# A change to a kernel

A Trainium2 kernel in Tile for eight cores. Each change is traced through the code before it is run; then its result is given, and at the end why.

## The inputs

From the reference program:

~~~python
D_MODEL = 1024
BATCH = 1
SEQ = 1024
DEPTH = 1
GRID_W = 64
CTX_LEN = 256
HEAD_DIM = 64
A_HEADS = 8
A_KV_HEADS = 2
A_GROUPS = A_HEADS // A_KV_HEADS
B_HEADS = 8
B_KV_HEADS = 2
B_GROUPS = B_HEADS // B_KV_HEADS
WINDOW = 128
BLOCK = 128
ROPE_THETA = 10000.0
D_FF = 2816
CONV_WIDTH = 3
LN_EPS = 1e-5
QK_EPS = 1e-6
N_MOD = 6
DEEPNORM_ALPHA = (2.0 * DEPTH) ** 0.25
DEEPNORM_BETA = (8.0 * DEPTH) ** -0.25
OFF_QA = 0
OFF_KA = OFF_QA + A_HEADS * HEAD_DIM
OFF_VA = OFF_KA + A_KV_HEADS * HEAD_DIM
OFF_QB = OFF_VA + A_KV_HEADS * HEAD_DIM
OFF_KB = OFF_QB + B_HEADS * HEAD_DIM
OFF_VB = OFF_KB + B_KV_HEADS * HEAD_DIM
OFF_GA = OFF_VB + B_KV_HEADS * HEAD_DIM
OFF_GB = OFF_GA + D_MODEL
IN_COLS = OFF_GB + D_MODEL
kernel_name = "hybrid_window_axial_gqa_convffn_dit_layer"
_drawn_inputs = setup_float32
def setup_float32(seed: int = 0) -> dict:
    key = jax.random.key(0)
    ks = jax.random.split(key, 24)
    f32 = jnp.float32
    def normal(k, shape, scale):
        return jax.random.normal(k, shape, f32) * scale
    L = DEPTH
    return {
        "x": normal(ks[0], (BATCH, SEQ, D_MODEL), 1.0),
        "c": normal(ks[1], (BATCH, D_MODEL), 1.0),
        "ctx": normal(ks[2], (BATCH, CTX_LEN, D_MODEL), 1.0),
        "c_ctx": normal(ks[3], (D_MODEL,), 1.0),
        "w_mod": normal(ks[4], (L, D_MODEL, N_MOD * D_MODEL), 0.5 * D_MODEL ** -0.5),
        "b_mod": normal(ks[5], (L, N_MOD * D_MODEL), 0.02),
        "w_in": normal(ks[6], (L, D_MODEL, IN_COLS), D_MODEL ** -0.5),
        "b_in": normal(ks[7], (L, IN_COLS), 0.02),
        "attn_sink": normal(ks[8], (L, A_HEADS), 0.5),
        "q_norm_g": 1.0 + normal(ks[9], (L, HEAD_DIM), 0.05),
        "k_norm_g": 1.0 + normal(ks[10], (L, HEAD_DIM), 0.05),
        "w_branch_a": normal(ks[11], (L, A_HEADS * HEAD_DIM, D_MODEL), (A_HEADS * HEAD_DIM) ** -0.5),
        "w_branch_b": normal(ks[12], (L, B_HEADS * HEAD_DIM, D_MODEL), (B_HEADS * HEAD_DIM) ** -0.5),
        "w_out": normal(ks[13], (L, D_MODEL, D_MODEL), DEEPNORM_BETA * D_MODEL ** -0.5),
        "ln1_g": 1.0 + normal(ks[14], (L, D_MODEL), 0.05),
        "ln1_b": normal(ks[15], (L, D_MODEL), 0.02),
        "w_up": normal(ks[16], (L, D_MODEL, 2 * D_FF), D_MODEL ** -0.5),
        "conv_w": normal(ks[17], (L, CONV_WIDTH, 2 * D_FF), CONV_WIDTH ** -0.5),
        "conv_b": normal(ks[18], (L, 2 * D_FF), 0.02),
        "w_down": normal(ks[19], (L, D_FF, D_MODEL), DEEPNORM_BETA * D_FF ** -0.5),
        "ln2_g": 1.0 + normal(ks[20], (L, D_MODEL), 0.05),
        "ln2_b": normal(ks[21], (L, D_MODEL), 0.02),
    }
def setup_float32(seed=0):
    import zlib
    import numpy as np
    out = dict(_drawn_inputs(seed))
    spreads = {}
    factors = {'ctx': 8.0,
     'c_ctx': 4.175,
     'b_mod': 6.204,
     'b_in': 8.0,
     'attn_sink': 8.0,
     'q_norm_g': 8.0,
     'k_norm_g': 8.0,
     'w_branch_a': 3.036,
     'ln1_b': 2.857,
     'conv_b': 8.0,
     'ln2_b': 2.756}
    for name, (base, spread) in spreads.items():
        noise = np.random.default_rng([zlib.crc32(name.encode()), seed]).standard_normal(out[name].shape)
        drawn = base * np.exp(spread * noise) if base else spread * noise
        out[name] = jnp.asarray(drawn.astype(out[name].dtype))
    for name, factor in factors.items():
        out[name] = (out[name] * factor).astype(out[name].dtype)
    return out
def setup_inputs():
    return {k: jnp.asarray(v).astype(jnp.bfloat16) for k, v in setup_float32(0).items()}
~~~

## The kernel

This version passes the check below.

~~~python
from contextlib import ExitStack
import ml_dtypes
import numpy as np
import concourse.bass as bass
import concourse.tile as tile
from concourse import mybir
F32 = mybir.dt.float32
F16 = mybir.dt.float16
BF16 = mybir.dt.bfloat16
ACT = mybir.ActivationFunctionType
ALU = mybir.AluOpType
AX = mybir.AxisListType
NC = 8
P = 128
D = 1024
KT = 8
FF = 2816
NFF = FF // P
CX = 32
NT = P + CX
ALPHA = 2.0 ** 0.25
LN_EPS = 1e-5
QK_EPS = 1e-6
NEG = -1.0e30
VO, CK, CV, SLOT = 256, 386, 450, 482
WIN = 386
DEPTH = 4
ALLCORES = ("core_a", "core_b", "hbm")
def input_shard_spec():
    return {
        "x": (None, ALLCORES, None),
        "ctx": (None, ALLCORES, None),
        "c": (None, ALLCORES),
        "c_ctx": (ALLCORES,),
        "w_mod": (None, ALLCORES, None),
    }
def _tables():
    pos = np.arange(1024)
    inv = 10000.0 ** (-np.arange(16, dtype=np.float64) / 16)
    d = np.arange(P) % 64
    ang = np.where(d[:, None] < 32, (pos // 64)[None, :], (pos % 64)[None, :]) * inv[d % 16][:, None]
    cos = np.cos(ang).astype(np.float16).reshape(P, NC, P).transpose(1, 0, 2)
    sin = np.sin(ang).astype(np.float16).reshape(P, NC, P).transpose(1, 0, 2)
    sel = np.zeros((NC, P, 2, NC), np.float16)
    for c in range(NC):
        if c > 0:
            sel[c, :, 1, c - 1] = 1
        if c < NC - 1:
            sel[c, :, 0, c + 1] = 1
    rope = np.concatenate([cos, sin, sel.reshape(NC, P, 2 * NC)], axis=2)
    i = np.arange(P)
    prev = np.where(i[None, :] >= i[:, None], 0.0, NEG)
    nxt = np.where(i[None, :] <= i[:, None], 0.0, NEG)
    full = np.full((P, P), NEG)
    masks = np.zeros((NC, P, 4, P), ml_dtypes.bfloat16)
    for c in range(NC):
        pm = prev if c > 0 else full
        nm = nxt if c < NC - 1 else full
        masks[c, :, 0], masks[c, :, 1], masks[c, :, 2], masks[c, :, 3] = pm, nm, pm.T, nm.T
    eye = np.eye(P)
    rot = np.zeros((P, P))
    for m in range(P):
        if m % 32 < 16:
            rot[m + 16, m] = -1.0
        else:
            rot[m - 16, m] = 1.0
    blk = (i[:, None] // 64 == i[None, :] // 64) / 64.0
    cst = np.concatenate([eye, -eye, rot, blk], axis=1).astype(np.float16)
    return rope.reshape(NC * P, -1), masks.reshape(NC * P, 4 * P), cst
def kernel(tc, ins, outs):
    nc = tc.nc
    pid = nc.partition_id()
    with tc.manual_schedule():
        _layer(tc, ins, outs[0], pid)
def _layer(tc, ins, out, pid):
    nc = tc.nc
    groups = [list(range(NC))]
    rope_np, mask_np, cst_np = _tables()
    rope_d = nc.inline_tensor(rope_np, name="rope_tab")
    mask_d = nc.inline_tensor(mask_np, name="mask_tab")
    cst_d = nc.inline_tensor(cst_np, name="cst_tab")
    x, ctx = ins["x"][0], ins["ctx"][0]
    w_mod, w_in = ins["w_mod"][0], ins["w_in"][0]
    w_up, w_down = ins["w_up"][0], ins["w_down"][0]
    def kp(ap):
        return ap.rearrange("(k p) c -> p k c", p=P)
    with ExitStack() as es:
        cp = es.enter_context(tc.sbuf_pool(name="cp", bufs=1))
        wp = es.enter_context(tc.sbuf_pool(name="wp", bufs=1))
        up = es.enter_context(tc.sbuf_pool(name="up", bufs=4))
        ap_ = es.enter_context(tc.sbuf_pool(name="ap", bufs=1))
        tp = es.enter_context(tc.sbuf_pool(name="tp", bufs=2))
        ps = es.enter_context(tc.psum_pool(name="ps", bufs=3))
        def st(shape=(P, 512), dt=F32):
            return ps.tile(list(shape), dt, name="st")
        def ob(shape=(P, 512), dt=F32):
            return ps.tile(list(shape), dt, name="ob", bufs=2)
        def mb_(shape=(P, 512), dt=F32):
            return ps.tile(list(shape), dt, name="mb")
        def order(inst, earlier, sync=False):
            for e_ in earlier:
                cls = mybir.DependencyClass.Sync if sync else mybir.DependencyClass.NoSync
                tc.add_manual_dep(inst.ins, e_.ins.name,
                                  mybir.DependencyInfo(cls, mybir.DependencyReason.DATA), reason="issue order")
            return inst
        SP, AQ = nc.sync, nc.scalar
        bulk = []
        def load(dst, src):
            i_ = SP.dma_start(out=dst, in_=src)
            if len(bulk) >= DEPTH:
                order(i_, [bulk[-DEPTH]], sync=True)
            bulk.append(i_)
            return i_
        class Gather:
            def __init__(self, *dsts):
                self.dsts, self.n = dsts, 0
                self.cm = tc.collective(replica_groups=groups, shared_outs=list(dsts), sems=len(dsts))
                self.cc = self.cm.__enter__()
            def send(self, dst, src):
                sem = self.cc.sems[self.n]
                inc = self.cc.remote_dma_broadcast_einops(dst, src, remote_sem=sem, repeat="R p f -> S p R f")
                self.cc.wait_inc(sem, inc, acquire=[self.dsts[self.n]])
                self.n += 1
                if self.n == len(self.dsts):
                    self.cm.__exit__(None, None, None)
        mall = cp.tile([P, NC, 32], F32, name="mall")
        ga = Gather(mall[:])
        cc2 = cp.tile([P, 2], BF16, name="cc2")
        AQ.dma_start(out=cc2[:, 0:1], in_=ins["c"].rearrange("o p -> p o"))
        AQ.dma_start(out=cc2[:, 1:2], in_=ins["c_ctx"].rearrange("(p o) -> p o", o=1))
        wm1 = up.tile([P, 2048], BF16, name="wup")
        for h in range(2):
            load(wm1[:, h * 1024:(h + 1) * 1024], w_mod[:, h * 1024:(h + 1) * 1024])
        cst = cp.tile([P, 4 * P], F16, name="cst")
        AQ.dma_start(out=cst[:], in_=cst_d[:, :])
        i16, ni16, rotm = cst[:, 0:P], cst[:, P:2 * P], cst[:, 2 * P:3 * P]
        rowsb = cp.tile([48, P], BF16, name="rowsb")
        AQ.dma_start(out=rowsb[:], in_=ins["b_mod"][0].rearrange("(k p) -> k p", p=P))
        xn = ap_.tile([P, D], BF16, name="xn")
        load(xn[:], x[:, :])
        cn = ap_.tile([CX, D], BF16, name="cn")
        load(cn[:], ctx[:, :])
        rows2 = cp.tile([54, P], BF16, name="rows2")
        b_in = ins["b_in"]
        SP.dma_start(out=rows2[0:28, :], in_=b_in[0].rearrange("(k p) -> k p", p=P))
        for r0, n_ in ((44, "q_norm_g"), (45, "k_norm_g")):
            SP.dma_start(out=rows2[r0:r0 + 1, :].rearrange("o (j d) -> o j d", j=2),
                         in_=ins[n_][:, :].unsqueeze(1).broadcast_to([1, 2, 64]))
        wkv = up.tile([P, KT, 2, 256], BF16, name="wup")
        wa = wp.tile([P, KT, 2, 512], BF16, name="wA")
        load(wkv[:, :, 1, :], kp(w_in)[:, :, 1280:1536])
        load(wkv[:, :, 0, :], kp(w_in)[:, :, 512:768])
        rope = cp.tile([P, 2 * P + 16], F16, name="rope")
        SP.dma_start(out=rope[:], in_=rope_d[bass.ds(pid * P, P), :])
        vb = cp.tile([P, 2, P], BF16, name="vb")
        SP.dma_start(out=vb[:, 0, :], in_=b_in[:, 640:768].broadcast_to([P, P]))
        SP.dma_start(out=vb[:, 1, :], in_=b_in[:, 1408:1536].broadcast_to([P, P]))
        for br, c0 in ((0, 768), (1, 0)):
            for h in range(2):
                load(wa[:, h * 4:(h + 1) * 4, br, :], kp(w_in)[:, h * 4:(h + 1) * 4, c0:c0 + 512])
        wg = wp.tile([P, KT, 2048], BF16, name="wB")
        def load_gate(h):
            return load(wg[:, :, h * 256:(h + 1) * 256], kp(w_in)[:, :, 1536 + h * 256:1792 + h * 256])
        ksrc = [ap_.tile([P, SLOT], F16, name="ksrc%d" % br) for br in range(2)]
        kall2 = ap_.tile([P, 2, NC, SLOT], F16, name="kall")
        kall = [kall2[:, br] for br in range(2)]
        vctx = ap_.tile([P, 2, 4, 65], F16, name="vctx")
        qall = ap_.tile([P, 2, 2, 4, P], F16, name="qall")
        mz = ap_.tile([P, 16, 65], F16, name="mz")
        vs = []
        for br in range(2):
            nc.vector.memset(ksrc[br][:], 0.0)
            for b_, n_ in ((0, P), (CK, CX)):
                nc.vector.memset(ksrc[br][64:65, b_:b_ + n_], 1.0)
                nc.vector.memset(ksrc[br][0:1, b_ + n_:b_ + 2 * n_], 1.0)
            vs.append(ksrc[br][:, VO:CK].rearrange("p (h c) -> p h c", c=65))
            nc.vector.memset(vs[br][:, :, 64:65], 1.0)
        nc.vector.memset(qall[:], 0.0)
        nc.vector.memset(mz[:], 0.0)
        epsq = cp.tile([P, 1], F32, name="epsq")
        nc.vector.memset(epsq[:], QK_EPS)
        epsz = cp.tile([P, 1], F32, name="epsz")
        nc.vector.memset(epsz[:], LN_EPS / ALPHA ** 2)
        epsl = cp.tile([P, 1], F32, name="epsl")
        nc.vector.memset(epsl[:], LN_EPS)
        onD = cp.tile([P, P], BF16, name="onD")
        nc.vector.memset(onD[:], 1.0 / D)
        nc.vector.memset(vctx[:, :, :, 64:65], 1.0)
        qa = [[qall[:, br, g] for g in range(2)] for br in range(2)]
        ib = cp.tile([P, P], BF16, name="ib")
        nc.gpsimd.tensor_copy(ib[:], i16)
        def warm(n, tile_, rhs):
            for _ in range(n):
                nc.tensor.matmul(tile_, onD[:], rhs, start=True, stop=True)
        nc.scalar.preload_act_table_set("natural_log_exp_and_others")
        th = cp.tile([P, 2], F32, name="th")
        nc.scalar.activation(th[:], cc2[:], ACT.Exp, scale=-1.0)
        AQ.dma_start(out=rows2[28:36, :], in_=ins["ln1_g"][0].rearrange("(k p) -> k p", p=P))
        AQ.dma_start(out=rows2[36:44, :], in_=ins["ln1_b"][0].rearrange("(k p) -> k p", p=P))
        for r0, c0 in ((46, 768), (50, 0)):
            AQ.dma_start(out=rows2[r0:r0 + 4, :].rearrange("j (g d) -> j g d", g=2),
                         in_=b_in[0, c0:c0 + 512].rearrange("(g j d) -> j g d", g=2, j=4))
        nc.vector.tensor_scalar(th[:], th[:], 1.0, None, ALU.add)
        nc.vector.reciprocal(th[:], th[:])
        sc = cp.tile([P, 2], F16, name="sc")
        nc.vector.tensor_tensor(sc[:], th[:], cc2[:], ALU.mult)
        pm = ob((P, 16, 2))
        for t in range(16):
            nc.tensor.matmul(pm[:, t, :], wm1[:, t * P:(t + 1) * P], sc[:], start=True, stop=True)
        msend = cp.tile([P, 32], F32, name="msend")
        nc.vector.tensor_copy(msend[:], pm[:].rearrange("p t c -> p (t c)"))
        ga.send(mall[:], msend[:])
        ga = Gather(kall[0], kall[1])
        xT = ap_.tile([P, KT, NT], F16, name="xT")
        tx = mb_((P, KT * P), BF16)
        for k in range(KT):
            nc.tensor.transpose(tx[:, k * P:(k + 1) * P], xn[:, k * P:(k + 1) * P], ib[:])
        nc.scalar.copy(xT[:, :, 0:P], tx[:].rearrange("p (k t) -> p k t", k=KT))
        tcx = mb_((P, KT * CX), BF16)
        for k in range(KT):
            nc.tensor.transpose(tcx[:, k * CX:(k + 1) * CX], cn[:, k * P:(k + 1) * P], ib[0:CX, 0:CX])
        nc.vector.tensor_copy(xT[:, :, P:NT], tcx[:].rearrange("p (k t) -> p k t", k=KT))
        tb = st((P, 48), BF16)
        nc.tensor.transpose(tb[:], rowsb[:], ib[0:48, 0:48])
        bmod = cp.tile([P, 48], F32, name="bmod")
        nc.vector.tensor_copy(bmod[:], tb[:])
        for b0 in (8, 32):
            nc.vector.tensor_scalar(bmod[:, b0:b0 + 8], bmod[:, b0:b0 + 8], 1.0, None, ALU.add)
        warm(5, st()[:], mz[:].rearrange("p a b -> p (a b)")[:, 0:512])
        t5 = st((P, 54), BF16)
        nc.tensor.transpose(t5[:], rows2[:], ib[0:54, 0:54])
        mod1 = cp.tile([P, 16, 2], F32, name="mod1")
        nc.vector.tensor_reduce(mod1[:].rearrange("p t c -> p (t c)"), mall[:].rearrange("p r f -> p f r"), AX.X, ALU.add)
        nc.vector.tensor_tensor(mod1[:], mod1[:], bmod[:, 0:16].unsqueeze(2).broadcast_to([P, 16, 2]), ALU.add)
        hT = ap_.tile([P, KT, NT], F16, name="hT")
        hct = tp.tile([P, KT, CX], F32, name="varp", bufs=1)
        nc.gpsimd.tensor_tensor(hct[:], xT[:, :, P:NT], mod1[:, 8:16, 1:2].broadcast_to([P, KT, CX]), ALU.mult)
        nc.gpsimd.tensor_tensor(hT[:, :, P:NT], hct[:], mod1[:, 0:8, 1:2].broadcast_to([P, KT, CX]), ALU.add)
        for k in range(KT):
            if k % 3 == 2:
                nc.scalar.activation(hT[:, k, 0:P], xT[:, k, 0:P], ACT.Identity,
                                     scale=mod1[:, 8 + k, 0:1], bias=mod1[:, k, 0:1])
            else:
                nc.vector.tensor_scalar(hT[:, k, 0:P], xT[:, k, 0:P], mod1[:, 8 + k, 0:1], mod1[:, k, 0:1],
                                        ALU.mult, ALU.add)
        hx = hT[:, :, 0:P]
        hc = hT[:, :, P:NT]
        vec = cp.tile([P, 54], F32, name="vec")
        nc.vector.tensor_copy(vec[:], t5[:])
        bin_, l1g, l1b = vec[:, 0:28], vec[:, 28:36], vec[:, 36:44]
        bq = vec[:, 46:54].rearrange("p (b j) -> p b j", b=2)
        cos, sin = rope[:, 0:P], rope[:, P:2 * P]
        cosg = cp.tile([P, 2, P], F16, name="cosg")
        rotg = cp.tile([P, 2, P], F16, name="rotg")
        def gains(j):
            nc.vector.tensor_scalar(rotg[:, j, :], rotm, vec[:, 44 + j:45 + j], None, ALU.mult)
            nc.vector.tensor_scalar(cosg[:, j, :], cos, vec[:, 44 + j:45 + j], None, ALU.mult)
        gains(1)
        pk = [ob((P, NT)), ob((P, NT))]
        pv, pvc = st((P, 256)), st((P, 2, CX))
        kt = tp.tile([P, 2, NT], F16, name="kt", bufs=1)
        sqk = tp.tile([P, NT], BF16, name="sqq", bufs=1)
        vk = tp.tile([P, NT], F32, name="varp", bufs=1)
        rk = tp.tile([P, NT], F16, name="rstd", bufs=1)
        ka, kb = tp.tile([P, 2, P], F16, name="ra"), tp.tile([P, 2, P], F16, name="rb")
        halves = ((0, slice(0, 64)), (1, slice(64, P)))
        def k_mm(br):
            for k in range(KT):
                nc.tensor.matmul(pk[br][:, 0:P], wkv[:, k, 1 - br, 0:P], hx[:, k, :], start=(k == 0), stop=(k == KT - 1))
            for k in range(KT):
                nc.tensor.matmul(pk[br][:, P:NT], wkv[:, k, 1 - br, 0:P], hc[:, k, :], start=(k == 0), stop=(k == KT - 1))
        def vc_mm(br):
            for k in range(KT):
                nc.tensor.matmul(pvc[:, br, :], wkv[:, k, 1 - br, P:256], hc[:, k, :], start=(k == 0), stop=(k == KT - 1))
        def v_out(br):
            nc.vector.tensor_tensor(vs[br][:, :, 0:64], pv[:, (1 - br) * P:(2 - br) * P].rearrange("p (h c) -> p h c", c=64),
                                    vb[:, 1 - br, :].rearrange("p (h c) -> p h c", c=64), ALU.add)
            b_ = 11 if br == 0 else 5
            nc.scalar.activation(ksrc[br][:, CV:CV + CX], pvc[:, br, :], ACT.Identity, bias=bin_[:, b_:b_ + 1])
        k_mm(0)
        for k in range(KT):
            nc.tensor.matmul(pv[:], hx[:, k, :], wkv[:, k, :, P:256], start=(k == 0), stop=(k == KT - 1))
        nc.vector.tensor_scalar(kt[:, 0, :], pk[0][:], bin_[:, 10:11], None, ALU.add)
        nc.scalar.activation(sqk[:], pk[0][:], ACT.Square, bias=bin_[:, 10:11])
        rpb, ssb, rpa = mb_((P, P)), mb_((P, NT)), mb_((P, P))
        nc.tensor.matmul(rpb[:], rotg[:, 1, :], kt[:, 0, 0:P], start=True, stop=True)
        nc.tensor.matmul(ssb[:], cst[:, 3 * P:4 * P], sqk[:], start=True, stop=True)
        nc.scalar.activation(vk[:], ssb[:], ACT.Ln, bias=epsq[:])
        nc.scalar.activation(rk[:], vk[:], ACT.Exp, scale=-0.5)
        for br in range(2):
            vc_mm(br)
        k_mm(1)
        nc.vector.tensor_tensor(ka[:, 0, :], kt[:, 0, 0:P], cosg[:, 1, :], ALU.mult)
        nc.vector.tensor_tensor(kb[:, 0, :], rpb[:], sin, ALU.mult)
        nc.vector.tensor_tensor(ka[:, 0, :], ka[:, 0, :], kb[:, 0, :], ALU.add)
        v_out(0)
        for g, s in halves:
            nc.vector.tensor_tensor(ksrc[0][s, g * P:(g + 1) * P], ka[s, 0, :], rk[s, 0:P], ALU.mult)
            klast = nc.vector.scalar_tensor_tensor(ksrc[0][s, CK + g * CX:CK + (g + 1) * CX], kt[s, 0, P:NT],
                                                   vec[s, 45:46], rk[s, P:NT], ALU.mult, ALU.mult)
        ga.send(kall[0], ksrc[0][:])
        nc.vector.tensor_scalar(kt[:, 1, :], pk[1][:], bin_[:, 4:5], None, ALU.add)
        nc.tensor.matmul(rpa[:], rotm, kt[:, 1, 0:P], start=True, stop=True)
        nc.vector.tensor_tensor(ka[:, 1, :], kt[:, 1, 0:P], cos, ALU.mult)
        for g, s in halves:
            nc.scalar.copy(ksrc[1][s, CK + g * CX:CK + (g + 1) * CX], kt[s, 1, P:NT])
        v_out(1)
        nc.vector.tensor_tensor(kb[:, 1, :], rpa[:], sin, ALU.mult)
        for g, s in halves:
            nc.vector.tensor_tensor(ksrc[1][s, g * P:(g + 1) * P], ka[s, 1, :], kb[s, 1, :], ALU.add)
        ga.send(kall[1], ksrc[1][:])
        order(load_gate(4), [klast], sync=True)
        for h in (5, 6, 7, 0, 1, 2, 3):
            load_gate(h)
        wm2 = up.tile([P, 4096], BF16, name="wup")
        for h in range(2):
            load(wm2[:, h * 2048:(h + 1) * 2048], w_mod[:, 2048 + h * 2048:4096 + h * 2048])
        mask = cp.tile([P, 4, P], BF16, name="mask")
        SP.dma_start(out=mask[:], in_=mask_d[bass.ds(pid * P, P), :])
        sinkb = cp.tile([P, 8], BF16, name="sinkb")
        SP.dma_start(out=sinkb[:], in_=ins["attn_sink"][:, :].broadcast_to([P, 8]))
        rows3 = cp.tile([P, 2, P], BF16, name="rows3")
        cwr = ins["conv_w"][0].rearrange("t (k p) -> (t k) p", p=P)
        SP.dma_start(out=rows3[0:88, 0, :], in_=cwr[0:88, :])
        SP.dma_start(out=rows3[0:44, 1, :], in_=cwr[88:132, :])
        SP.dma_start(out=rows3[44:88, 1, :], in_=ins["conv_b"][0].rearrange("(k p) -> k p", p=P))
        wba = wp.tile([P, 4, D], BF16, name="wba")
        wbb = wp.tile([P, 4, D], BF16, name="wbb")
        wo = wp.tile([P, KT, D], BF16, name="wo")
        for w_, n_ in ((wbb, "w_branch_b"), (wba, "w_branch_a")):
            for h in range(2):
                load(w_[:, h * 2:h * 2 + 2], kp(ins[n_][0])[:, h * 2:h * 2 + 2])
        for h in range(4):
            load(wo[:, h * 2:h * 2 + 2], kp(ins["w_out"][0])[:, h * 2:h * 2 + 2])
        gains(0)
        hbg = cp.tile([P, 16], F32, name="hbg")
        nc.vector.tensor_scalar(hbg[:], vec[:, 12:28], 0.5, None, ALU.mult)
        f2 = lambda z: z.rearrange("p j t -> p (j t)")
        tg = ap_.tile([P, 16, P], F16, name="tg")
        def gate_mm(dst, m):
            for k in range(KT):
                nc.tensor.matmul(dst, wg[:, k, m * P:(m + 1) * P], hx[:, k, :], start=(k == 0), stop=(k == KT - 1))
        def gate_act(src, m):
            nc.scalar.activation(tg[:, m, :], src, ACT.Tanh, scale=0.5, bias=hbg[:, m:m + 1])
        qts = []
        for br in range(2):
            pq = ob()
            wv = wa[:, :, br, :].rearrange("p k (g j d) -> p k j g d", g=2, j=4)
            for j in range(4):
                for k in range(KT):
                    for g in range(2):
                        nc.tensor.matmul(pq[g * 64:(g + 1) * 64, j * P:(j + 1) * P], wv[:, k, j, g, :], hx[:, k, :],
                                         start=(k == 0), stop=(k == KT - 1))
            qt = tp.tile([P, 512], F16, name="qt")
            for j in range(4):
                nc.scalar.activation(qt[:, j * P:(j + 1) * P], pq[:, j * P:(j + 1) * P], ACT.Identity,
                                     bias=bq[:, br, j:j + 1])
            if br == 0:
                sqq = tp.tile([P, 512], BF16, name="sqq", bufs=1)
                nc.scalar.activation(sqq[:], qt[:], ACT.Square)
            qts.append(qt)
        v3 = lambda z: z.rearrange("p (j t) -> p j t", j=4)
        ssq, rpq = st(), st()
        nc.tensor.matmul(ssq[:], cst[:, 3 * P:4 * P], sqq[:], start=True, stop=True)
        vq = tp.tile([P, 512], F32, name="varp", bufs=1)
        rq = tp.tile([P, 512], F16, name="rstd", bufs=1)
        nc.scalar.activation(vq[:], ssq[:], ACT.Ln, bias=epsq[:])
        rqi = nc.scalar.activation(rq[:], vq[:], ACT.Exp, scale=-0.5)
        nc.scalar.preload_act_table_set("exp_and_others")
        for br in range(2):
            ct, rt = ((cosg[:, 0, :], rotg[:, 0, :]), (cos, rotm))[br]
            if br == 1:
                rpq = st()
            nc.tensor.matmul(rpq[:], rt, qts[br][:], start=True, stop=True)
            a = tp.tile([P, 512], F16, name="ra")
            b = tp.tile([P, 512], F16, name="rb")
            nc.vector.tensor_tensor(v3(a[:]), v3(qts[br][:]), ct.unsqueeze(1).broadcast_to([P, 4, P]), ALU.mult)
            nc.vector.tensor_tensor(v3(b[:]), v3(rpq[:]), sin.unsqueeze(1).broadcast_to([P, 4, P]), ALU.mult)
            if br == 0:
                nc.vector.tensor_tensor(a[:], a[:], b[:], ALU.add)
            for g in range(2):
                s = slice(g * 64, g * 64 + 64)
                if br == 0:
                    nc.vector.tensor_tensor(f2(qa[br][g][s]), a[s, :], rq[s, :], ALU.mult)
                else:
                    nc.vector.tensor_tensor(f2(qa[br][g][s]), a[s, :], b[s, :], ALU.add)
        shp = [P, KT, 2, 256]
        chunks = []
        def load_up(ch, w_):
            for gv in range(2):
                load(w_[:, :, gv, :], kp(w_up)[:, :, gv * FF + ch * 256:gv * FF + (ch + 1) * 256])
            chunks.append(w_)
        load_up(0, up.tile(shp, BF16, name="wup"))
        wu3 = wp.tile([P, 3] + shp[1:], BF16, name="wA")
        for ch in range(1, 4):
            load_up(ch, wu3[:, ch - 1])
        for ch in range(4, 6):
            load_up(ch, up.tile(shp, BF16, name="wup"))
        mall2 = cp.tile([P, NC, 32], F32, name="mall2")
        ga = Gather(mall2[:])
        kwin = ap_.tile([P, 2, WIN], F16, name="kwin")
        for n, off in ((0, 7), (1, 1)):
            nc.gpsimd.dma_start(out=kwin[:, n, :], in_=kall[1][:, bass.ds((pid + off) % 8, 1), 0:WIN])
        kcx = [ap_.tile([P, 3, 2 * P], F16, name="kcx%d" % br) for br in range(2)]
        spread = lambda br: (kcx[br][:].rearrange("p c (r t) -> p c r t", t=CX),
                             kall[br][:, :, CK:SLOT].rearrange("p r (c t) -> p c r t", t=CX))
        nc.scalar.copy(*spread(0))
        nc.gpsimd.tensor_copy(*spread(1))
        mx = cp.tile([P, 8, 3], F32, name="mx")
        oT = ap_.tile([P, 8, P], F16, name="oT")
        on = ap_.tile([P, 2, 8, 64], F16, name="on")
        den = cp.tile([P, 2, 8], F32, name="den")
        sink = cp.tile([P, 8], F32, name="sink")
        sk8 = cp.tile([P, 8], F32, name="sk8")
        def rows(br, g):
            pr = ob((P, 4, P))
            row = 64 if g == 0 else 0
            for j in range(4):
                nc.tensor.matmul(pr[0:65, j, :], mz[:, br * 8 + g * 4 + j, :], ni16, start=True, stop=True)
            nc.scalar.copy(qa[br][g][row:row + 1], pr[row:row + 1])
        def max_b(g):
            q_ = qa[0][g]
            hs = slice(g * 4, g * 4 + 4)
            for j in range(4):
                for h in range(2):
                    pt = mb_()
                    nc.tensor.matmul(pt[:], q_[:, j, :], kall[0][:, h * 4:(h + 1) * 4, g * P:(g + 1) * P], start=True, stop=True)
                    nc.vector.tensor_reduce(mx[:, g * 4 + j, h:h + 1], pt[:], AX.X, ALU.max)
                    yield
            for jj in range(2):
                pt = mb_((P, 2, 256))
                for j in range(2):
                    nc.tensor.matmul(pt[:, j, :], q_[:, jj * 2 + j, :], kcx[0][:, g, :], start=True, stop=True)
                nc.vector.tensor_reduce(mx[:, g * 4 + jj * 2:g * 4 + jj * 2 + 2, 2], pt[:], AX.X, ALU.max)
                yield
            nc.vector.tensor_reduce(mz[:, hs, 64 if g == 0 else 0], mx[:, hs, :], AX.X, ALU.max)
        def max_a(g):
            q_ = qa[1][g]
            hs = slice(g * 4, g * 4 + 4)
            for j in range(4):
                pt = mb_((P, 320))
                win = pt[:, 0:256].rearrange("p (n t) -> p n t", n=2)
                nc.tensor.matmul(win, q_[:, j, :], kwin[:, :, g * P:(g + 1) * P], start=True, stop=False)
                nc.tensor.matmul(win, ib[:], mask[:, 0:2, :], start=False, stop=True)
                nc.tensor.matmul(pt[:, 256:320], q_[:, j, :], kcx[1][:, g, 0:64], start=True, stop=True)
                nc.vector.tensor_reduce(mx[:, g * 4 + j, 0:1], pt[:], AX.X, ALU.max)
                yield
                pt = mb_((P, 320))
                nc.tensor.matmul(pt[:, 0:P], q_[:, j, :], ksrc[1][:, g * P:(g + 1) * P], start=True, stop=True)
                nc.tensor.matmul(pt[:, P:320], q_[:, j, :], kcx[1][:, g, 64:256], start=True, stop=True)
                nc.vector.tensor_reduce(mx[:, g * 4 + j, 1:2], pt[:], AX.X, ALU.max)
                yield
            nc.vector.tensor_copy(mx[:, hs, 2], sk8[:, hs])
            nc.vector.tensor_reduce(mz[:, 8 + g * 4:12 + g * 4, 64 if g == 0 else 0], mx[:, hs, :], AX.X, ALU.max)
        def attend(br, g):
            q_ = qa[br][g].rearrange("p j t -> p (j t)")
            vcol = slice(VO + g * 65, VO + g * 65 + 65)
            tiles = []
            if br == 0:
                for r_ in range(NC):
                    tiles.append((kall[0][:, r_, g * P:(g + 1) * P], kall[0][:, r_, vcol], None))
            else:
                tiles.append((ksrc[1][:, g * P:(g + 1) * P], vs[1][:, g, :], None))
            for t in range(2):
                tiles.append((kcx[br][:, g, t * P:(t + 1) * P], vctx[:, t, (1 - br) * 2 + g, :], None))
            if br == 1:
                for n in range(2):
                    tiles.append((kwin[:, n, g * P:(g + 1) * P], kwin[:, n, vcol], n))
            po = ob((P, 4, 65))
            nt = len(tiles)
            pts = []
            def pvmm(i):
                for j in range(4):
                    nc.tensor.matmul(po[:, j, :], pts[i][:, j * P:(j + 1) * P], tiles[i][1],
                                     start=(i == 0 and j == 0), stop=(i == nt - 1), skip_group_check=True)
            for i, (k_, v_, n) in enumerate(tiles):
                s_ = st()
                nc.tensor.matmul(s_[:], k_, q_, start=True, stop=(n is None))
                if n is not None:
                    nc.tensor.matmul(s_[:].rearrange("p (j t) -> p j t", j=4), ib[:],
                                     mask[:, 2 + n, :].unsqueeze(1).broadcast_to([P, 4, P]), start=False, stop=True)
                pt = tp.tile([P, 512], F16, name="pt", bufs=4)
                nc.scalar.activation(pt[:], s_[:], ACT.Exp, scale=0.125)
                pts.append(pt)
                if i > 1:
                    pvmm(i - 2)
                yield
            pvmm(nt - 2)
            pvmm(nt - 1)
            hs = slice(g * 4, g * 4 + 4)
            dn = den[:, br, hs]
            if br == 1:
                es_ = tp.tile([P, 4], F32, name="es")
                mcol = mz[:, 8 + g * 4:12 + g * 4, 64 if g == 0 else 0]
                nc.vector.scalar_tensor_tensor(es_[:], mcol, -0.125, sink[:, hs], ALU.mult, ALU.add)
                nc.scalar.activation(es_[:], es_[:], ACT.Exp)
                nc.vector.tensor_tensor(dn, po[:, :, 64], es_[:], ALU.add)
                nc.vector.reciprocal(dn, dn)
            else:
                nc.vector.reciprocal(dn, po[:, :, 64])
            nc.vector.tensor_tensor(on[:, br, hs, :], po[:, :, 0:64], dn.unsqueeze(2).broadcast_to([P, 4, 64]), ALU.mult)
            yield
        def weave(main, side, every):
            n_ = 0
            for _ in main:
                n_ += 1
                if n_ % every == 0:
                    next(side, None)
            for _ in side:
                pass
        def chain(*gs):
            for g_ in gs:
                yield from g_
        def gates_into(tile_, m0, n_):
            for mm in range(n_):
                gate_mm(tile_[:, mm * P:(mm + 1) * P], m0 + mm)
                yield
            for mm in range(n_):
                gate_act(tile_[:, mm * P:(mm + 1) * P], m0 + mm)
        def vctx_out(br):
            tv = mb_((P, 2, P), F16)
            for t in range(2):
                nc.tensor.transpose(tv[:, t, :], kcx[br][:, 2, t * P:(t + 1) * P], i16)
            nc.scalar.copy(vctx[:, :, (1 - br) * 2:(2 - br) * 2, 0:64], tv[:].rearrange("p t (h d) -> p t h d", h=2))
        for _ in max_b(0):
            pass
        rows(0, 0)
        vctx_out(0)
        weave(attend(0, 0), max_b(1), 1)
        rows(0, 1)
        nc.vector.tensor_copy(sink[:], sinkb[:])
        nc.vector.tensor_scalar(sk8[:], sink[:], 8.0, None, ALU.mult)
        vctx_out(1)
        weave(attend(0, 1), chain(max_a(0), gates_into(mb_(), 8, 4)), 1)
        rows(1, 0)
        pm2 = ob((P, 32))
        for t in range(32):
            nc.tensor.matmul(pm2[:, t:t + 1], wm2[:, t * P:(t + 1) * P], sc[:, 0:1], start=True, stop=True)
        msend2 = cp.tile([P, 32], F32, name="msend2")
        nc.vector.tensor_copy(msend2[:], pm2[:])
        ga.send(mall2[:], msend2[:])
        eall = cp.tile([P, NC, KT, 2], F16, name="eall")
        ga = Gather(eall[:])
        mg = ap_.tile([P, KT, P], F16, name="kwin2")
        ma = ap_.tile([P, KT, P], F16, name="xn")
        fl = lambda z: z.rearrange("p k t -> p (k t)")
        def branch(br):
            w_, g0 = ((wbb, 8), (wba, 0))[br]
            to = mb_((P, 512), F16)
            for j in range(4):
                nc.tensor.transpose(to[:, j * P:(j + 1) * P], on[:, br, 2 * j:2 * j + 2, :].rearrange("p h d -> p (h d)"), i16)
            nc.scalar.copy(oT[:, br * 4:br * 4 + 4, :].rearrange("p j t -> p (j t)"), to[:])
            yield
            dst = ma if br == 0 else mg
            for h in range(4):
                pbr = mb_((P, 2, P))
                for m in (2 * h, 2 * h + 1):
                    for j in range(4):
                        nc.tensor.matmul(pbr[:, m % 2, :], w_[:, j, m * P:(m + 1) * P], oT[:, br * 4 + j, :],
                                         start=(j == 0), stop=(j == 3))
                ks = slice(2 * h, 2 * h + 2)
                nc.vector.scalar_tensor_tensor(dst[:, ks, :], tg[:, g0 + 2 * h:g0 + 2 * h + 2, :], 1.0, pbr[:],
                                               ALU.add, ALU.mult)
                if br == 1:
                    nc.vector.tensor_tensor(mg[:, ks, :], mg[:, ks, :], ma[:, ks, :], ALU.add)
                yield
        weave(attend(1, 0), chain(max_a(1), gates_into(mb_(), 12, 4)), 1)
        rows(1, 1)
        weave(attend(1, 1), chain(gates_into(mb_(), 0, 4), branch(0)), 1)
        for _ in gates_into(mb_(), 4, 4):
            pass
        load_up(6, up.tile(shp, BF16, name="wup"))
        wu4 = wp.tile([P, 4] + shp[1:], BF16, name="wB")
        for ch in range(7, 11):
            load_up(ch, wu4[:, ch - 7])
        for _ in branch(1):
            pass
        mod2 = cp.tile([P, 32], F32, name="mod2")
        nc.vector.tensor_reduce(mod2[:], mall2[:].rearrange("p r f -> p f r"), AX.X, ALU.add)
        nc.vector.tensor_tensor(mod2[:], mod2[:], bmod[:, 16:48], ALU.add)
        gate1, shift2, scale2, gate2 = (mod2[:, i_ * 8:(i_ + 1) * 8] for i_ in range(4))
        g1h = cp.tile([P, KT], F32, name="g1h")
        nc.vector.tensor_scalar(g1h[:], gate1, 0.5 / ALPHA, None, ALU.mult)
        g2x = ap_.tile([P, KT, P], F16, name="cn")
        nc.gpsimd.tensor_copy(g2x[:], gate2.unsqueeze(2).broadcast_to([P, KT, P]))
        z = ap_.tile([P, KT, P], F16, name="z")
        sqz = ap_.tile([P, KT, P], BF16, name="on")
        pstat = st((P, 2, P))
        def stats(m):
            nc.tensor.matmul(pstat[:, 0, :], onD[:], z[:, m, :], start=(m == 0), stop=False, skip_group_check=True)
            nc.tensor.matmul(pstat[:, 1, :], onD[:], sqz[:, m, :], start=False, stop=(m == KT - 1), skip_group_check=True)
        for m in range(KT):
            py = mb_((P, P))
            for k in range(KT):
                nc.tensor.matmul(py[:], wo[:, k, m * P:(m + 1) * P], mg[:, k, :], start=(k == 0), stop=(k == KT - 1))
            nc.vector.scalar_tensor_tensor(z[:, m, :], py[:], g1h[:, m:m + 1], xT[:, m, 0:P], ALU.mult, ALU.add)
            nc.scalar.activation(sqz[:, m, :], z[:, m, :], ACT.Square)
            if m > 2:
                stats(m - 3)
        nc.scalar.preload_act_table_set("natural_log_exp_and_others")
        gs2 = cp.tile([P, KT], F32, name="gs2")
        nc.vector.tensor_tensor(gs2[:], scale2, l1g, ALU.mult)
        bs2 = cp.tile([P, KT], F32, name="bs2")
        nc.vector.tensor_tensor(bs2[:], scale2, l1b, ALU.mult)
        nc.vector.tensor_tensor(bs2[:], bs2[:], shift2, ALU.add)
        for m in range(KT - 3, KT):
            stats(m)
        warm(12, ob()[:], oT[:, 0:4, :].rearrange("p j t -> p (j t)"))
        mean16 = ap_.tile([P, P], F16, name="mean16")
        nc.vector.tensor_copy(mean16[:], pstat[:, 0, :])
        msq = ap_.tile([P, P], F32, name="msq")
        nc.scalar.activation(msq[:], pstat[:, 0, :], ACT.Square)
        var = ap_.tile([P, P], F32, name="var")
        nc.vector.tensor_tensor(var[:], pstat[:, 1, :], msq[:], ALU.subtract)
        nc.scalar.activation(var[:], var[:], ACT.Ln, bias=epsz[:])
        rst = ap_.tile([P, P], F16, name="rst")
        nc.scalar.activation(rst[:], var[:], ACT.Exp, scale=-0.5)
        h2 = ap_.tile([P, KT, 130], F16, name="h2")
        esend = cp.tile([P, KT, 2], F16, name="esend")
        ze = cp.tile([P, KT, 2], F32, name="ze")
        eb = lambda v: v[:, 0:P:P - 1].unsqueeze(1).broadcast_to([P, KT, 2])
        fb = lambda v: v[:].unsqueeze(2).broadcast_to([P, KT, 2])
        mb = lambda v: v[:].unsqueeze(1).broadcast_to([P, 4, P])
        nc.vector.tensor_tensor(ze[:], z[:, :, 0:P:P - 1], eb(mean16), ALU.subtract)
        nc.vector.tensor_tensor(z[:, 0:4, :], z[:, 0:4, :], mb(mean16), ALU.subtract)
        nc.vector.tensor_tensor(ze[:], ze[:], eb(rst), ALU.mult)
        nc.vector.tensor_tensor(ze[:], ze[:], fb(gs2), ALU.mult)
        nc.vector.tensor_tensor(esend[:], ze[:], fb(bs2), ALU.add)
        ga.send(eall[:].rearrange("p r k s -> p r (k s)"), esend[:].rearrange("p k s -> p (k s)"))
        x1 = ap_.tile([P, KT, P], F16, name="hT")
        ag = cp.tile([P, 2, KT], F32, name="ag")
        for h in range(2):
            ks = slice(h * 4, h * 4 + 4)
            if h == 1:
                nc.vector.tensor_tensor(z[:, ks, :], z[:, ks, :], mb(mean16), ALU.subtract)
            nc.vector.tensor_tensor(z[:, ks, :], z[:, ks, :], mb(rst), ALU.mult)
            for k in range(h * 4, h * 4 + 4):
                if h == 0:
                    nc.scalar.activation(h2[:, k, 1:129], z[:, k, :], ACT.Identity, scale=gs2[:, k:k + 1], bias=bs2[:, k:k + 1])
                else:
                    nc.vector.tensor_scalar(h2[:, k, 1:129], z[:, k, :], gs2[:, k:k + 1], bs2[:, k:k + 1], ALU.mult, ALU.add)
        nc.vector.tensor_scalar(ag[:, 0, :], l1g, ALPHA, None, ALU.mult)
        nc.vector.tensor_scalar(ag[:, 1, :], l1b, ALPHA, None, ALU.mult)
        for k in range(KT):
            nc.gpsimd.tensor_scalar(x1[:, k, :], z[:, k, :], ag[:, 0, k:k + 1], ag[:, 1, k:k + 1], ALU.mult, ALU.add)
        wd = []
        for k0, n_, nm in ((0, 4, "wbb"), (4, 4, "wba"), (8, 8, "wo")):
            w_ = wp.tile([P, n_, D], BF16, name=nm)
            for k in range(k0, k0 + n_, 2):
                load(w_[:, k - k0:k - k0 + 2], kp(w_down)[:, k:k + 2])
            wd += [w_[:, i_] for i_ in range(n_)]
        gb2 = ap_.tile([P, 2, D], BF16, name="gb2")
        load(gb2[:, 0, :], ins["ln2_g"][:, :].broadcast_to([P, D]))
        load(gb2[:, 1, :], ins["ln2_b"][:, :].broadcast_to([P, D]))
        cvw = cp.tile([P, 2, 88], F32, name="cvw")
        for j in range(2):
            t6 = mb_((P, 88), BF16)
            nc.tensor.transpose(t6[:], rows3[0:88, j, :], ib[0:88, 0:88])
            nc.vector.tensor_copy(cvw[:, j, :], t6[:])
        w0, w1, w2, cb = cvw[:, 0, 0:44], cvw[:, 0, 44:88], cvw[:, 1, 0:44], cvw[:, 1, 44:88]
        actT = ap_.tile([P, NFF, P], F16, name="kall")
        n_up = [0]
        def bank(shape, dt=F32):
            n_up[0] += 1
            return (mb_, st, ob, mb_, st, mb_, st, ob)[n_up[0] % 8](shape, dt)
        def up_mm(m, pu, cols, hcols):
            w_ = chunks[m // 2]
            cs = slice((m % 2) * P, (m % 2) * P + P)
            for gv in range(2):
                for k in range(KT):
                    nc.tensor.matmul(pu[:, gv, cols], w_[:, k, gv, cs], h2[:, k, hcols], start=(k == 0), stop=(k == KT - 1))
        pend = []
        def conv(m, pu):
            tt = []
            for gv in range(2):
                c_ = gv * NFF + m
                t_ = tp.tile([P, P], F32, name=("cva", "cvb")[gv], bufs=3)
                nc.scalar.activation(t_[:], pu[:, gv, 1:129], ACT.Identity, scale=w1[:, c_:c_ + 1], bias=cb[:, c_:c_ + 1])
                tt.append(t_)
            for o_, wt in ((0, w0), (2, w2)):
                for gv in range(2):
                    c_ = gv * NFF + m
                    t_ = tt[gv]
                    nc.vector.scalar_tensor_tensor(t_[:], pu[:, gv, o_:o_ + P], wt[:, c_:c_ + 1], t_[:], ALU.mult, ALU.add)
            pend.append((m, tt))
        def finish():
            m, tt = pend.pop(0)
            sg = tp.tile([P, P], F32, name="sg")
            nc.scalar.activation(sg[:], tt[0][:], ACT.Silu)
            nc.gpsimd.tensor_tensor(actT[:, m, :], sg[:], tt[1][:], ALU.mult)
        EARLY = 5
        held = []
        for m in range(EARLY):
            pu = bank((P, 2, 130))
            up_mm(m, pu, slice(1, 129), slice(1, 129))
            held.append(pu)
        hal = cp.tile([P, 2, KT, NC], F16, name="hal")
        sel = rope[:, 2 * P:2 * P + 16].rearrange("p (s r) -> p s r", s=2)
        for s_ in range(2):
            nc.vector.tensor_tensor(hal[:, s_], eall[:, :, :, s_].rearrange("p r k -> p k r"),
                                    sel[:, s_, :].unsqueeze(1).broadcast_to([P, KT, NC]), ALU.mult)
            col = 129 if s_ == 0 else 0
            with nc.allow_low_precision("one non-zero term"):
                nc.vector.tensor_reduce(h2[:, :, col], hal[:, s_], AX.X, ALU.add)
        for m in range(EARLY):
            up_mm(m, held[m], slice(0, 130, 129), slice(0, 130, 129))
        for m in range(EARLY):
            conv(m, held[m])
            if m > 0:
                finish()
        x1n = ap_.tile([P, D], F16, name="xn")
        g2b = ap_.tile([P, D], F16, name="mz")
        for m in range(EARLY, NFF):
            pu = bank((P, 2, 130))
            up_mm(m, pu, slice(0, 130), slice(0, 130))
            conv(m, pu)
            finish()
            if m in (8, 9):
                hs = slice((m - 8) * 512, (m - 7) * 512)
                tx = bank((P, 512), F16)
                for k in range(4):
                    nc.tensor.transpose(tx[:, k * P:(k + 1) * P], x1[:, (m - 8) * 4 + k, :], i16)
                nc.scalar.copy(x1n[:, hs], tx[:])
            if m in (10, 11):
                hs = slice((m - 10) * 512, (m - 9) * 512)
                pg2 = bank((P, 512))
                for k in range(4):
                    nc.tensor.matmul(pg2[:, k * P:(k + 1) * P], g2x[:, (m - 10) * 4 + k, :], i16, start=True, stop=True)
                nc.scalar.copy(g2b[:, hs], pg2[:])
            if m == 15:
                for k0, n_ in ((16, 4), (20, 2)):
                    w_ = up.tile([P, n_, D], BF16, name="wup")
                    for k in range(k0, k0 + n_, 2):
                        load(w_[:, k - k0:k - k0 + 2], kp(w_down)[:, k:k + 2])
                    wd += [w_[:, i_] for i_ in range(n_)]
        finish()
        nc.scalar.preload_act_table_set("natural_log_exp_and_others")
        fall = wp.tile([P, NC, D], BF16, name="wA")
        ga = Gather(fall[:])
        z2 = ap_.tile([P, D], F32, name="tg")
        cuts = (0, 512, 896, 1024)
        stt = cp.tile([P, 3, 6], F32, name="stt")
        for h in range(3):
            hs = slice(cuts[h], cuts[h + 1])
            pd = mb_((P, cuts[h + 1] - cuts[h]))
            for k in range(NFF):
                nc.tensor.matmul(pd[:], actT[:, k, :], wd[k][:, hs], start=(k == 0), stop=(k == NFF - 1))
            nc.vector.tensor_tensor(z2[:, hs], pd[:], g2b[:, hs], ALU.mult)
            nc.vector.tensor_tensor(z2[:, hs], z2[:, hs], x1n[:, hs], ALU.add)
            nc.vector.bn_stats(stt[:, h, :], z2[:, hs])
        mv = cp.tile([P, 2], F32, name="mv")
        nc.vector.bn_aggr(mv[:], stt[:].rearrange("p a b -> p (a b)"))
        r2 = cp.tile([P, 1], F32, name="r2")
        nc.scalar.activation(r2[:], mv[:, 1:2], ACT.Ln, bias=epsl[:])
        nc.scalar.activation(r2[:], r2[:], ACT.Exp, scale=-0.5)
        fin = ap_.tile([P, D], BF16, name="oT")
        n2 = ap_.tile([P, D], F16, name="z")
        for h in range(2):
            hs = slice(h * 512, h * 512 + 512)
            nc.vector.tensor_scalar(n2[:, hs], z2[:, hs], mv[:, 0:1], r2[:], ALU.subtract, ALU.mult)
            nc.vector.tensor_tensor(n2[:, hs], n2[:, hs], gb2[:, 0, hs], ALU.mult)
            nc.vector.tensor_tensor(fin[:, hs], n2[:, hs], gb2[:, 1, hs], ALU.add)
        ga.send(fall[:], fin[:])
        SP.dma_start(out=out[0].rearrange("(r p) d -> p r d", p=P), in_=fall[:])
~~~

## The check

Each version is built for the chip and then run in the instruction-level simulator with its race detector on. The run must end, and the outputs must be finite and agree with the reference within bounds. A version can fail by a data race, a semaphore race, a deadlock, NaN or inf, wrong values, a read of memory that it has not written, or a refusal by the build. The simulator fills memory that was never written with NaN and refuses most reads of bytes that still belong to an earlier tile. Tile gives a tile its slot at its first write; tiles of one tag take their slots in the order in which the code first writes them, while other ready work may be reordered; a deadlock over slots is found when the kernel is built.

## Change 1, to the kernel above

~~~diff
--- before.py
+++ after.py
@@ -500,39 +500,60 @@
                 nc.vector.reciprocal(dn, po[:, :, 64])
             nc.vector.tensor_tensor(on[:, br, hs, :], po[:, :, 0:64], dn.unsqueeze(2).broadcast_to([P, 4, 64]), ALU.mult)
             yield
-        def weave(main, side, every):
-            n_ = 0
-            for _ in main:
-                n_ += 1
-                if n_ % every == 0:
-                    next(side, None)
-            for _ in side:
-                pass
-        def chain(*gs):
-            for g_ in gs:
-                yield from g_
-        def gates_into(tile_, m0, n_):
-            for mm in range(n_):
-                gate_mm(tile_[:, mm * P:(mm + 1) * P], m0 + mm)
+        def gates(m0, n_):
+            for m in range(m0, m0 + n_):
+                pg = mb_((P, P))
+                for k in range(KT):
+                    nc.tensor.matmul(pg[:], wg[:, k, m * P:(m + 1) * P], hx[:, k, :], start=(k == 0), stop=(k == KT - 1))
+                nc.scalar.activation(tg[:, m, :], pg[:], ACT.Tanh, scale=0.5, bias=hbg[:, m:m + 1])
                 yield
-            for mm in range(n_):
-                gate_act(tile_[:, mm * P:(mm + 1) * P], m0 + mm)
+        def run(g_, n_=1000):
+            for _ in range(n_):
+                if next(g_, g_) is g_:
+                    break
+        def one(f, *args):
+            f(*args)
+            yield
         def vctx_out(br):
             tv = mb_((P, 2, P), F16)
             for t in range(2):
                 nc.tensor.transpose(tv[:, t, :], kcx[br][:, 2, t * P:(t + 1) * P], i16)
             nc.scalar.copy(vctx[:, :, (1 - br) * 2:(2 - br) * 2, 0:64], tv[:].rearrange("p t (h d) -> p t h d", h=2))
-        for _ in max_b(0):
-            pass
+        gb_, ga_ = gates(8, 8), gates(0, 8)
+        m0, m1, m2, m3 = max_b(0), max_b(1), max_a(0), max_a(1)
+        a0, a1, a2, a3 = attend(0, 0), attend(0, 1), attend(1, 0), attend(1, 1)
+        run(m0, 3)
+        for _ in range(4):
+            run(m0, 2)
+            run(gb_, 1)
+        run(m0)
         rows(0, 0)
         vctx_out(0)
-        weave(attend(0, 0), max_b(1), 1)
-        rows(0, 1)
+        run(m1, 3)
+        for i in range(10):
+            run(a0, 1)
+            run(m1, 1)
+            if i == 7:
+                run(gb_, 1)
+            if i == 8:
+                rows(0, 1)
         nc.vector.tensor_copy(sink[:], sinkb[:])
         nc.vector.tensor_scalar(sk8[:], sink[:], 8.0, None, ALU.mult)
+        run(a0)
         vctx_out(1)
-        weave(attend(0, 1), chain(max_a(0), gates_into(mb_(), 8, 4)), 1)
-        rows(1, 0)
+        run(m2, 2)
+        for i in range(10):
+            run(a1, 1)
+            if i < 6:
+                run(m2, 1)
+            elif i == 8:
+                rows(1, 0)
+            else:
+                run(gb_, 1)
+        run(m2)
+        run(m3, 1)
+        run(a1)
+        run(m3, 2)
         pm2 = ob((P, 32))
         for t in range(32):
             nc.tensor.matmul(pm2[:, t:t + 1], wm2[:, t * P:(t + 1) * P], sc[:, 0:1], start=True, stop=True)
@@ -564,11 +585,22 @@
                 if br == 1:
                     nc.vector.tensor_tensor(mg[:, ks, :], mg[:, ks, :], ma[:, ks, :], ALU.add)
                 yield
-        weave(attend(1, 0), chain(max_a(1), gates_into(mb_(), 12, 4)), 1)
+        for i in range(5):
+            run(a2, 1)
+            run(m3, 1)
+        run(m3)
+        run(gb_)
+        run(a2)
+        run(ga_, 1)
         rows(1, 1)
-        weave(attend(1, 1), chain(gates_into(mb_(), 0, 4), branch(0)), 1)
-        for _ in gates_into(mb_(), 4, 4):
-            pass
+        run(ga_, 2)
+        br0 = branch(0)
+        for i in range(5):
+            run(a3, 1)
+            run(ga_, 1)
+        run(a3)
+        run(br0)
+        run(ga_)
         load_up(6, up.tile(shp, BF16, name="wup"))
         wu4 = wp.tile([P, 4] + shp[1:], BF16, name="wB")
         for ch in range(7, 11):
~~~

### Trace

1. The diff, hunk by hunk.
 - `weave`, `chain` and `gates_into` go. `gates(m0, n_)` takes one `mb_((P, P))` bank per gate column block and writes `tg[:, m, :]`. `run` advances a generator up to `n_` times. `one` is never called.
 - The branch-b section is rescheduled: m0, gb_, `rows(0, 0)`, `vctx_out(0)`, then a0 with m1 and `rows(0, 1)` at i == 8. This touches tags `mb`, `st`, `ob`, and `mx`, `mz`, `qa`, `tg`.
 - a1 runs with m2, `rows(1, 0)` at i == 8, and gb_; then m2, m3, a1 are run on before `pm2`.
 - a2 runs with m3; then the rest of gb_, one ga_, `rows(1, 1)`, a3 with ga_, then `branch(0)` and the rest of ga_, before `wu4` reuses tag `wB`.

2. PSUM space and the new gate tiles. Tags `st` (3), `ob` (2) and `mb` (3) make 8 banks, unchanged. Each `pg` is 128 fp32, 512 bytes in a 2 KiB bank, written by eight matmuls with start at k = 0, then read by one ScalarE Tanh into SBUF before the next `mb` tile is requested. No open group shares its bank, so the `first_mm` clearing over a whole bank that the Trainium skill's PSUM page describes has nothing to spoil. Engines and operands are those of the former `gate_mm`/`gate_act`, so the legality check closes.

3. Does every gate column appear before its reader? gb_ has 8 yields: four in the m0 loop, one at i = 7, three at i = 6, 7, 9 of the a1 loop, so m = 8..15 are written; `run(gb_)` ends it. ga_ gets 1 + 2 + 5 = 8, m = 0..7. `branch(0)` reads `tg[:, 8..15]` after that and `branch(1)` reads 0..7 after `run(ga_)`. `wu4` is loaded over `wg` only after the last gate matmul in program order, and Tile's release covers that write-after-read. No gap there.

4. m0 and `rows(0, 0)`. `max_b` yields 8 times in the j, h loops and twice in jj, 10 in all; the line `nc.vector.tensor_reduce(mz[:, hs, 64 if g == 0 else 0], ...)` stands after the last yield and so needs the 11th `next`. `run(m0, 3)` plus 4 × 2 gives 11, and `run(m0)` finds it exhausted. `rows(0, 0)` therefore reads finished maxima.

5. m1 and `rows(0, 1)`. `run(m1, 3)`, then one per trip: i = 0 makes the 4th, i = 7 the 11th, which writes `mz[:, 4:8, 0]`. `rows(0, 1)` comes at i = 8. One trip to spare.

6. The `ob` ring of two. `rows(0, 0)`'s `pr`, a0's `po` (first written at the third trip, by `pvmm(0)`), `rows(0, 1)`'s `pr` on the first slot, then a1's `po` after `run(a0)` has done the last reads of a0's `po`. Then `rows(1, 0)`, `pm2` after `run(a1)`, a2's `po`, `rows(1, 1)` after `run(a2)`, a3's `po`. No tile needs a slot whose release depends on a later instruction, so there is no cycle.

7. m2 and `rows(1, 0)`: is `mz[:, 8:12, 64]` written before it is read? `max_a` yields twice per j for j = 0..3, 8 yields. After the eighth stand `nc.vector.tensor_copy(mx[:, hs, 2], sk8[:, hs])` and `nc.vector.tensor_reduce(mz[:, 8 + g * 4:12 + g * 4, 64 if g == 0 else 0], mx[:, hs, :], AX.X, ALU.max)`, reached only by the 9th `next`.
 - `run(m2, 2)` makes 2. In the a1 loop `if i < 6: run(m2, 1)` makes 3 at i = 0 and 8 at i = 5. At i = 6 and 7 the `else` advances gb_. At i = 8, `rows(1, 0)` is issued. At i = 9, gb_ again. Only then does `run(m2)` make the 9th.
 - So `rows(1, 0)` precedes the reduction in program order. Its matmul reads `mz[:, 8 + j, :]` as `nc.vector.memset(mz[:], 0.0)` left it. Tile orders the later write behind this read; it cannot supply the new value. Nothing calls `rows(1, 0)` again.

8. What follows. `qa[1][0]` row 64 receives −0 rather than minus the row maximum, so scores of `attend(1, 0)` are unshifted. The memory is written, hence not a read fault, and ordered, hence not a race. `es_` uses the true maximum read later: `mcol` times −0.125 plus sink, which also disagrees with the numerators.

9. Wrong values, or inf? `pt` is F16 and holds exp(s / 8); fp16 ends at 65504, so s / 8 above about 11.1 overflows. Branch a has no QK norm: `kt[:, 1]` is raw. Queries have spread about 1.1. Context is drawn with factor 8 and `c_ctx` with 4.175, so modulated context has spread near 8 × 1.7, about 14, and context keys nearly the same. A 64-long product then has spread about 8 × 1.1 × 14, or 120, and s / 8 about 15. Over 256 context keys the row maximum is commonly 30 to 45: exp is about 1e13 to 1e19, finite in fp32 but inf in fp16.
 - An inf in `pt` makes `po[:, :, 64]` inf through the column of ones, its reciprocal 0, and `po[:, :, 0:64]` inf or NaN; inf × 0 gives NaN in `on[:, 1, 0:4]`. `branch(1)` carries it to `mg`, to `z` and to the output.

10. m3 and `rows(1, 1)`: 1 + 2 + 5 = 8, then `run(m3)` is the 9th, before `rows(1, 1)`. That one is complete. `vctx_out(1)` precedes a2, and a0, a1 both end before `branch(0)` transposes `on[:, 0]`.

11. Weighing. Slots, gate coverage and the other three maxima are in order. The one fault is the ninth step of m2 falling after `rows(1, 0)`; it is certain on every schedule, because program order fixes it. Unshifted context scores pass the fp16 range by a wide margin, so inf and then NaN are expected ahead of a mere disagreement in finite values.

Verdict before the run: it produces NaN or inf (chance of passing: 3 in 100).

### Result

The version produced NaN or inf.

~~~text
concourse.bass_interp.WorkerFailure: Worker process crashed during simulation: 1 (exit code 1), 2 (exit code 1), 3 (exit code 1), 4 (exit code 1), 5 (exit code 1), 6 (exit code 1), 7 (exit code 1), 8 (exit code 1)
Worker 1 raised bass_rust.NonfiniteError: the PE array's copy of I-1078's weights has 3881 nonfinite elements, 23.687744140625%
(The other workers' errors are in this exception's `raised`, and on stderr.)
~~~

## Trying a fix

Step 7 found this: `rows(1, 0)` precedes the ninth `next` of m2. 3881 is 23.69 percent of 16384, one 128 by 128 weight load, likely a `pt` slice in `pvmm` holding step 9's inf. The ninth advance must come by i = 7; raising the bound `i < 6` supplies it.

~~~diff
--- before.py
+++ after.py
@@ -545,5 +545,5 @@
         for i in range(10):
             run(a1, 1)
-            if i < 6:
+            if i < 7:
                 run(m2, 1)
             elif i == 8:
~~~

m2 now gets 2 + 7 = 9 advances, so its `mz` reduction is written at i = 6, before `rows(1, 0)` at i = 8. gb_ reaches 4 + 1 + 2 = 7 columns; `run(gb_)` writes m = 15 before `branch(0)`. The other maxima keep their counts, and the order of `ob` tiles is unchanged. An `mb` bank is still read before the next is requested. A fault hidden behind the NaN is the remaining risk. Chance of passing: 93 in 100.

The patched version passed the check.

The pass confirms that the ninth `next` of m2 before `rows(1, 0)` removes the nonfinite values; it does not confirm which operand held them, and the patched version was not run on a chip. The patch cures the fault. It gives up one interleaved gate block, m = 15, now left to `run(gb_)`. "must come by i = 7" is too strict: any point before the call at i == 8 serves. Another place is `run(m2, 2)`, raised to 3 (not run).

## Why change 1 failed

The deciding rule has two parts: a generator's lines after its last yield run only on one further `next`, and Tile orders a read against the writes that precede it in program order, so a later write cannot supply it. Before the change, `weave` stepped `chain(max_a(0), ...)` once for each of the 11 yields of `attend(0, 1)`, so the ninth step ran before `rows(1, 0)`.

A chip would be harmed too: the code gives it the same zero shift, while `es_` uses the true maximum, so the softmax is wrong even without overflow (not run).

The trace in hindsight. The cause named is the right one, and step 7 decided it by its count.

The result agrees with step 9 that nonfinite values come ahead of a finite disagreement: nonfinite weights stopped the run. Step 9's sizes remain estimates from the input factors, and the message does not show whether its inf × 0 end was reached. The mismatch with `es_` in step 8 belongs to the same fault, and the patched version does not have it.

To carry over. When a draining loop over a generator is replaced by counted steps, count the yields plus the one further step that runs the code after the last yield, and check that it comes before the first reader of what that code writes.
